# A change to a kernel

A Trainium2 kernel in Tile for eight cores. Each change is traced through the code before it is run; then its result is given, and at the end why.

## The inputs

From the reference program:

~~~python
D_MODEL = 2048
BATCH = 1
SEQ = 512
DEPTH = 1
CHUNK = 64
N_META = 16
QB = 128
N_BUCKETS = 32
MAX_DISTANCE = 128
A_HEADS = 8
A_HEAD_DIM = 128
KV_RANK = 256
IDX_HEADS = 16
IDX_DIM = 64
TOPK_MAX = 256
B_HEADS = 8
B_QK_DIM = 64
B_V_DIM = 128
A_WIDTH = A_HEADS * A_HEAD_DIM
B_WIDTH = B_HEADS * B_V_DIM
IN_SIZES = (A_WIDTH, KV_RANK, A_WIDTH, IDX_HEADS * IDX_DIM, IDX_DIM, IDX_HEADS,
            2 * B_HEADS * B_QK_DIM, 2 * B_HEADS * B_QK_DIM, B_WIDTH, B_WIDTH,
            D_MODEL, D_MODEL)
IN_WIDTH = (3 * A_WIDTH + KV_RANK + IDX_HEADS * IDX_DIM + IDX_DIM + IDX_HEADS
            - A_WIDTH + 4 * B_HEADS * B_QK_DIM + 2 * B_WIDTH + 2 * D_MODEL)
EPS = 1e-6
kernel_name = "chunk_causal_dsa_diffattn_gated_hybrid"
_drawn_inputs = setup_float32
def setup_float32(seed: int = 0) -> dict:
    key = jax.random.key(0)
    ks = jax.random.split(key, 18)
    f32 = jnp.float32
    nrm = lambda k, shape, s: jax.random.normal(k, shape, f32) * s
    L = DEPTH
    return {
        "x": nrm(ks[0], (BATCH, SEQ, D_MODEL), 1.0),
        "meta_tokens": nrm(ks[1], (N_META, D_MODEL), 1.0),
        "rel_bias": nrm(ks[2], (N_BUCKETS, A_HEADS + B_HEADS), 0.5),
        "pre_norm_w": 1.0 + nrm(ks[3], (L, D_MODEL), 0.02),
        "w_in": nrm(ks[4], (L, D_MODEL, IN_WIDTH), D_MODEL ** -0.5),
        "kv_norm_w": 1.0 + nrm(ks[5], (L, KV_RANK), 0.02),
        "w_uk": nrm(ks[6], (L, KV_RANK, A_HEADS, A_HEAD_DIM), KV_RANK ** -0.5),
        "w_uv": nrm(ks[7], (L, KV_RANK, A_HEADS, A_HEAD_DIM), KV_RANK ** -0.5),
        "idx_k_norm_w": 1.0 + nrm(ks[8], (L, IDX_DIM), 0.02),
        "idx_k_norm_b": nrm(ks[9], (L, IDX_DIM), 0.02),
        "diff_lambda": nrm(ks[10], (L, 4, B_QK_DIM), 0.1),
        "diff_subln_w": 1.0 + nrm(ks[11], (L, B_V_DIM), 0.02),
        "w_o_a": nrm(ks[12], (L, A_WIDTH, D_MODEL), A_WIDTH ** -0.5),
        "w_o_b": nrm(ks[13], (L, B_WIDTH, D_MODEL), B_WIDTH ** -0.5),
        "w_out": nrm(ks[14], (L, D_MODEL, D_MODEL), D_MODEL ** -0.5),
        "post_norm_w": 1.0 + nrm(ks[15], (L, D_MODEL), 0.02),
    }
def setup_float32(seed=0):
    import zlib
    import numpy as np
    out = dict(_drawn_inputs(seed))
    spreads = {}
    factors = {'kv_norm_w': 8.0,
     'idx_k_norm_w': 4.185,
     'idx_k_norm_b': 4.735,
     'diff_subln_w': 3.893,
     'post_norm_w': 3.881}
    for name, (base, spread) in spreads.items():
        noise = np.random.default_rng([zlib.crc32(name.encode()), seed]).standard_normal(out[name].shape)
        drawn = base * np.exp(spread * noise) if base else spread * noise
        out[name] = __import__('jax').numpy.asarray(drawn.astype(out[name].dtype))
    for name, factor in factors.items():
        out[name] = (out[name] * factor).astype(out[name].dtype)
    return out
def setup_inputs():
    return {k: jnp.asarray(v).astype(jnp.bfloat16) for k, v in setup_float32(0).items()}
~~~

## The kernel

This version passes the check below.

~~~python
import math
import numpy as np
import ml_dtypes
import concourse.bass as bass
from concourse import mybir
from concourse.replica_groups import PhysicalAddress, get_dma_mask_from_physical, logical_to_physical_core_id
BF = mybir.dt.bfloat16
F16 = mybir.dt.float16
F32 = mybir.dt.float32
ACT = mybir.ActivationFunctionType
OP = mybir.AluOpType
GROUP = [list(range(8))]
EPS = 1e-6
NEG = -1e30
T = 528
MAX8 = (("core_a", "core_b", "hbm"))
def input_shard_spec():
    return {
        "x": (None, MAX8, None),
        "w_uk": (None, None, MAX8, None),
        "w_uv": (None, None, MAX8, None),
        "w_o_a": (None, None, MAX8),
        "w_o_b": (None, None, MAX8),
        "w_out": (None, None, MAX8),
        "post_norm_w": (None, MAX8),
    }
def _onehot():
    rel = np.arange(-527, 129)
    n = np.abs(rel)
    large = 8 + np.floor(np.log(np.maximum(n, 1) / 8.0) / math.log(16.0) * 8 + 1e-9).astype(int)
    b = np.where(rel > 0, 16, 0) + np.where(n < 8, n, np.minimum(large, 15))
    oh = np.zeros((32, 656), np.float32)
    oh[b, np.arange(656)] = 1.0
    return oh.astype(ml_dtypes.bfloat16)
def _rankmask():
    m = np.zeros((8, T), np.float32)
    for c in range(8):
        m[c, 80 + 64 * c:] = NEG
    return m
def kernel(tc, ins, outs):
    with tc.sbuf_pool(name="sb", bufs=1) as sb, tc.psum_pool(name="ps", bufs=1) as ps, tc.manual_schedule():
        _body(tc, ins, outs, sb, ps)
def _body(tc, ins, outs, sb, ps):
    nc = tc.nc
    x = ins["x"]
    w_in = ins["w_in"]
    ds = bass.ds
    pe, act, dve, pool = nc.tensor, nc.scalar, nc.vector, nc.gpsimd
    c_ident = nc.inline_tensor(np.eye(128, dtype=np.float32), "c_ident")
    c_onehot = nc.inline_tensor(_onehot(), "c_onehot")
    c_rmask = nc.inline_tensor(_rankmask(), "c_rmask")
    fd = nc.dram_tensor("fd", [128, 656], BF)
    fd2 = nc.dram_tensor("fd2", [128, 656], BF)
    def mm_ps(dt=F32):
        return ps.tile([128, 512 if dt == F32 else 1024], dt, tag="mm", bufs=3, name="mmps")
    def s_ps(dt=F32):
        return ps.tile([128, 1024], dt, tag="s", bufs=2, name="sps")
    def po_ps():
        return ps.tile([128, 512], F32, tag="po", bufs=1, name="pops")
    def rsq(dst, src, n, p0, p1, w=1):
        dve.tensor_scalar(dst, src, 1.0 / n, EPS, OP.mult, OP.add)
        pool.tensor_tensor(dst, dst, mhalf[p0:p1, 0:w], OP.pow)
    kto = sb.tile([128, 2, 64], F16, tag="w1", bufs=4, name="kto")
    kto2 = sb.tile([128, 2, 64], F16, name="kto2")
    own = sb.tile([80, 2048], BF, tag="t4", bufs=1, name="own")
    nc.sync.dma_start(out=own[0:64, :], in_=x[0])
    nc.sync.dma_start(out=own[64:80, :], in_=ins["meta_tokens"][:, :])
    idf = sb.tile([128, 128], F32, name="idf")
    act.dma_start(out=idf[:], in_=c_ident[:, :])
    gin = sb.tile([16, 128], BF, name="gin")
    act.dma_start(out=gin[:], in_=ins["pre_norm_w"][0].rearrange("(k p) -> k p", p=128))
    wr = w_in[0].rearrange("(k p) c -> p k c", p=128)
    w_ck = sb.tile([128, 16, 256], BF, tag="wo", bufs=1, name="w_ck")
    nc.sync.dma_start(out=w_ck[:], in_=wr[:, :, 1024:1280])
    w_iq = []
    for c in range(4):
        w = sb.tile([128, 4, 1104], BF, tag="w2", bufs=4, name="w_iq")
        nc.sync.dma_start(out=w[:], in_=wr[:, 4 * c:4 * c + 4, 2304:3408])
        w_iq.append(w)
        if c == 1:
            pid = nc.sync.partition_id()
            rbc = sb.tile([32, 2], BF, name="rbc")
            nc.sync.dma_start(out=rbc[:, 0:1], in_=ins["rel_bias"][:, ds(pid, 1)])
            nc.sync.dma_start(out=rbc[:, 1:2], in_=ins["rel_bias"][:, ds(pid + 8, 1)])
            oneh = sb.tile([32, 656], BF, name="oneh")
            nc.sync.dma_start(out=oneh[:], in_=c_onehot[:, :])
    def win_cols(base, width):
        return w_in[0, :, ds(base + pid * width, width)].rearrange("(k p) c -> p k c", p=128)
    def w1(base, nm):
        w = sb.tile([128, 16, 128], BF, tag="w1", bufs=4, name=nm)
        nc.sync.dma_start(out=w[:], in_=win_cols(base, 128))
        return w
    def w2(src, nm):
        w = sb.tile([128, 16, 256], BF, tag="w2", bufs=4, name=nm)
        nc.sync.dma_start(out=w[:], in_=src)
        return w
    w_kb = w1(4432, "w_kb")
    w_vb = sb.tile([128, 16, 128], BF, tag="w1", bufs=4, name="w_vb")
    w_zb = sb.tile([128, 16, 128], BF, tag="w1", bufs=4, name="w_zb")
    rmask = sb.tile([64, T], F32, name="rmask")
    nc.sync.dma_start(out=rmask[:], in_=c_rmask[ds(pid, 1), :].broadcast_to([64, T]))
    scr = sb.tile([128, 8], F32, name="scr")
    dve.memset(scr[:], 0.0)
    act.activation(scr[:, 0:4], scr[:, 4:8], ACT.Exp)
    kvw = sb.tile([80, 256], BF, name="kvw")
    act.dma_start(out=kvw[:], in_=ins["kv_norm_w"][0].partition_broadcast(80))
    iknw = sb.tile([80, 64], BF, name="iknw")
    act.dma_start(out=iknw[:], in_=ins["idx_k_norm_w"][0].partition_broadcast(80))
    iknb = sb.tile([80, 64], BF, name="iknb")
    act.dma_start(out=iknb[:], in_=ins["idx_k_norm_b"][0].partition_broadcast(80))
    zeros = sb.tile([128, 512], F16, name="zeros")
    dve.memset(zeros[:], 0.0)
    onesf = sb.tile([80, 128], F32, name="onesf")
    dve.memset(onesf[:], 1.0)
    mhalf = sb.tile([128, 8], F32, name="mhalf")
    dve.memset(mhalf[:], -0.5)
    idb = sb.tile([128, 128], BF, name="idb")
    idh = sb.tile([128, 128], F16, name="idh")
    gT = sb.tile([128, 16], F32, name="gT")
    uT = sb.tile([128, 16, T], F16, tag="big", bufs=1, name="uT")
    uhl = sb.tile([128, 16, 2, 80], F16, name="uhl")
    hr64 = sb.tile([64, 8, 256], BF, name="hr64")
    KT = sb.tile([128, 4, T], F16, name="KT")
    SMr = sb.tile([64, 8, T], BF, name="SMr")
    def warm(n):
        for i in range(n):
            pe.matmul(pw_[:], zeros[:, 0:128], zeros[:], start=True, stop=True)
    with tc.collective(replica_groups=GROUP, shared_outs=[uT[:], hr64[:], KT[:], SMr[:]], sems=5) as cc:
        sem = cc.sems
        spq = s_ps()
        spk = s_ps()
        pik = spk[:, 0:512]
        pw_ = po_ps()
        for g in range(2):
            pe.matmul(spq[:, 512 * g:512 * g + 512], zeros[:, 0:128], zeros[:], start=True, stop=False, skip_group_check=True)
        warm(5)
        dve.tensor_copy(idb[:], idf[:])
        pg = mm_ps(BF)
        pe.transpose(pg[:, 0:16], gin[:], idb[0:16, 0:16])
        dve.tensor_copy(gT[:], pg[:, 0:16])
        sqa = sb.tile([80, 1056], BF, tag="L", bufs=4, name="sqa")
        sqb = sb.tile([80, 992], BF, tag="L", bufs=4, name="sqb")
        st_own = sb.tile([80, 2], F32, name="st_own")
        act.activation(sqa[:], own[:, 0:1056], ACT.Square, accum_out=st_own[:, 0:1])
        dve.tensor_tensor_reduce(sqb[:], own[:, 1056:2048], own[:, 1056:2048], 1.0, 0.0, OP.mult, OP.add, st_own[:, 1:2])
        tmpf = sb.tile([128, 4, 320], F32, tag="t5", bufs=1, name="tmpf")
        tv = [tmpf[:, c, :].rearrange("p (k f) -> p k f", k=4) for c in range(4)]
        def t1(c):
            p = mm_ps(BF)
            for k in range(4):
                pe.transpose(p[:, 80 * k:80 * k + 80], own[:, 128 * (4 * c + k):128 * (4 * c + k) + 128], idb[0:80, 0:80])
            dve.tensor_tensor(tv[c], p[:, 0:320].rearrange("p (k f) -> p k f", k=4),
                              gT[:, 4 * c:4 * c + 4].unsqueeze(2).broadcast_to([128, 4, 80]), OP.mult)
        dve.tensor_tensor(st_own[:, 0:1], st_own[:, 0:1], st_own[:, 1:2], OP.add)
        rsq(st_own[:, 0:1], st_own[:, 0:1], 2048, 0, 80)
        t1(0)
        t1(1)
        diag = sb.tile([80, 80], F32, name="diag")
        dve.tensor_scalar(diag[:], idf[0:80, 0:80], st_own[:, 0:1], None, OP.mult)
        warm(3)
        pr = mm_ps()
        pe.matmul(pr[:, 0:80], onesf[:], diag[:], start=True, stop=True)
        t1(2)
        Rb = sb.tile([128, 80], F32, name="Rb")
        dve.tensor_copy(Rb[:], pr[:, 0:80])
        warm(2)
        def t2(c):
            dve.tensor_tensor(tv[c], tv[c], Rb[:].unsqueeze(1).broadcast_to([128, 4, 80]), OP.mult)
            act.copy(uhl[:, 4 * c:4 * c + 4, 0, :], tv[c])
        t2(0)
        t1(3)
        for c in range(1, 4):
            t2(c)
        for c in range(4):
            dve.tensor_tensor(uhl[:, 4 * c:4 * c + 4, 1, :], tv[c], uhl[:, 4 * c:4 * c + 4, 0, :], OP.subtract)
        dve.tensor_copy(idh[:], idf[:])
        act.copy(uT[:, :, 0:16], uhl[:, :, 0, 64:80])
        for h in range(2):
            inc = cc.remote_dma_broadcast_einops(uT[:, 8 * h:8 * h + 8, 16:T], uhl[:, 8 * h:8 * h + 8, 0, 0:64],
                                                 remote_sem=sem[0], repeat="R p k c -> S p k (R c)")
        cc.wait_inc(sem[0], 2 * inc, acquire=[uT[:, :, 16:T]])
        pck = mm_ps()
        for hl in range(2):
            for k in range(16):
                pe.matmul(pck[0:80, 0:256], uhl[:, k, hl, :], w_ck[:, k, :], start=hl + k == 0, stop=hl + k == 16)
        st_c = sb.tile([80, 1], F32, name="st_c")
        jk = sb.tile([80, 256], F32, name="jk")
        act.activation(jk[:], pck[0:80, 0:256], ACT.Square, accum_out=st_c[:])
        rsq(st_c[:], st_c[:], 256, 0, 80)
        pk = sb.tile([80, 4, 128], F16, name="pk")
        dve.scalar_tensor_tensor(pk[:, 2:4, :].rearrange("p a b -> p (a b)"), pck[0:80, 0:256], st_c[:, 0:1], kvw[:], OP.mult, OP.mult)
        def send_keys(f0, i, src):
            p = mm_ps(F16)
            for f in range(2):
                pe.transpose(p[:, 80 * f:80 * f + 80], pk[:, f0 + f, :], idh[0:80, 0:80])
            pv = p[:, 0:160].rearrange("p (f c) -> p f c", f=2)
            dve.tensor_copy(src[:], pv[:, :, 0:64])
            act.copy(KT[:, f0:f0 + 2, 0:16], pv[:, :, 64:80])
            inc = cc.remote_dma_broadcast_einops(KT[:, f0:f0 + 2, 16:T], src[:], remote_sem=sem[i], repeat="R p f c -> S p f (R c)")
            cc.wait_inc(sem[i], inc, acquire=[KT[:, f0:f0 + 2, 16:T]])
        for c in range(4):
            for k in range(4):
                for hl in range(2):
                    pe.matmul(pik[0:80, 0:80], uhl[:, 4 * c + k, hl, :], w_iq[c][:, k, 1024:1104], start=c + k + hl == 0, stop=c + k + hl == 7)
            for R in range(8):
                for k in range(4):
                    pe.matmul(spq[:, 128 * R:128 * R + 128], w_iq[c][:, k, 128 * R:128 * R + 128],
                              uhl[:, 4 * c + k, :, 0:64], start=False, stop=c + k == 6, skip_group_check=True)
        iw2 = sb.tile([128, 8], F32, name="iw2")
        iwb = sb.tile([64, 8], F32, name="iwb")
        iwv = pik[0:64, 64:80].rearrange("p (j e h) -> p j e h", j=4, e=2)
        dve.tensor_copy(iw2[0:64, :].rearrange("p (j h) -> p j h", j=4), iwv[:, :, 0, :])
        mu = sb.tile([80, 2], F32, name="mu")
        ikc = sb.tile([80, 64], F32, name="ikc")
        dve.tensor_scalar(ikc[:], pik[0:80, 0:64], -1.0 / 64, None, OP.mult, OP.add, accum_out=mu[:, 0:1])
        dve.tensor_copy(iwb[:].rearrange("p (j h) -> p j h", j=4), iwv[:, :, 1, :])
        pi = mm_ps()
        pe.matmul(pi[64:128, 0:8], idf[0:64, 0:64], iwb[:], start=True, stop=True)
        dve.tensor_scalar(ikc[:], pik[0:80, 0:64], mu[:, 0:1], None, OP.add)
        act.activation(jk[:, 0:64], ikc[:], ACT.Square, accum_out=mu[:, 1:2])
        rsq(mu[:, 1:2], mu[:, 1:2], 64, 0, 80)
        dve.scalar_tensor_tensor(ikc[:], ikc[:], mu[:, 1:2], iknw[:], OP.mult, OP.mult)
        dve.tensor_tensor(ikc[:], ikc[:], iknb[:], OP.add)
        dve.tensor_copy(pk[:, 0, 0:64], ikc[:])
        dve.tensor_copy(pk[:, 0, 64:128], ikc[:])
        for e in range(2):
            dve.tensor_tensor(pk[:, 1, 64 * e:64 * e + 64], ikc[:], pk[:, 0, 0:64], OP.subtract)
        act.copy(iw2[64:128, :], pi[64:128, 0:8])
        rb2 = sb.tile([32, 2, 128], BF, name="rb2")
        dve.tensor_copy(rb2[:], rbc[:].unsqueeze(2).broadcast_to([32, 2, 128]))
        F = []
        for i, dr in ((1, fd), (0, fd2)):
            fsb = sb.tile([128, 656], BF, tag="fsb", bufs=2, name="fsb")
            for c0, c1 in ((0, 512), (512, 656)):
                pf = mm_ps()
                pe.matmul(pf[:, 0:c1 - c0], rb2[:, i, :], oneh[:, c0:c1], start=True, stop=True)
                act.copy(fsb[:, c0:c1], pf[:, 0:c1 - c0])
            nc.sync.dma_start(out=dr[:, :], in_=fsb[:])
            Ft = sb.tile([128, T], BF, name="F%d" % i)
            F.append(Ft)
        FB, FA = F
        send_keys(0, 2, kto)
        send_keys(2, 3, kto2)
        inc = cc.remote_dma_broadcast_einops(hr64[:], own[0:64, :].rearrange("p (s c) -> p s c", s=8),
                                             remote_sem=sem[1], rearrange="R p S c -> S p R c")
        cc.wait_inc(sem[1], inc, acquire=[hr64[:]])
        iqr = sb.tile([128, 8, 2, 64], F16, name="iqr")
        for g in range(2):
            pq = spq[:, 512 * g:512 * g + 512].rearrange("p (r h q) -> p r h q", r=4, h=2)
            iql = sb.tile([128, 4, 64], F32, tag="iql", bufs=2, name="iql")
            act.copy(iql[:], pq[:, :, 1, :])
            dve.tensor_tensor(iql[:], pq[:, :, 0, :], iql[:], OP.add)
            act.copy(iqr[:, 4 * g:4 * g + 4, 0, :], iql[:])
            dve.tensor_tensor(iqr[:, 4 * g:4 * g + 4, 1, :], iql[:], iqr[:, 4 * g:4 * g + 4, 0, :], OP.subtract)
        w_qb = sb.tile([128, 16, 128], BF, tag="w1", bufs=4, name="w_qb")
        nc.sync.dma_start(out=w_qb[:], in_=win_cols(3408, 128))
        nc.sync.dma_start(out=FB[:], in_=bass.AP(tensor=fd, offset=127, ap=[[655, 128], [1, T]]))
        nc.sync.dma_start(out=FA[:], in_=bass.AP(tensor=fd2, offset=127, ap=[[655, 128], [1, T]]))
        nc.sync.dma_start(out=w_vb[:], in_=win_cols(5456, 128))
        nc.sync.dma_start(out=w_zb[:], in_=win_cols(6480, 128))
        lp = sb.tile([128, 4, 64], BF, name="lp")
        nc.sync.dma_start(out=lp[:], in_=ins["diff_lambda"][0].partition_broadcast(128))
        slw = sb.tile([128, 128], BF, name="slw")
        nc.sync.dma_start(out=slw[:], in_=ins["diff_subln_w"][0].partition_broadcast(128))
        wuk = sb.tile([128, 2, 128], BF, name="wuk")
        nc.sync.dma_start(out=wuk[:], in_=ins["w_uk"][0, :, 0, :].rearrange("(k p) c -> p k c", p=128))
        wuv = sb.tile([128, 2, 128], BF, name="wuv")
        nc.sync.dma_start(out=wuv[:], in_=ins["w_uv"][0, :, 0, :].rearrange("(k p) c -> p k c", p=128))
        w_qa = w1(0, "w_qa")
        w_gb = w2(win_cols(9552, 256), "w_gb")
        w_za = w1(1280, "w_za")
        w_ga = w2(win_cols(7504, 256), "w_ga")
        w_o = sb.tile([128, 16, 256], BF, tag="w2", bufs=4, name="w_o")
        nc.sync.dma_start(out=w_o[:, 0:8, :], in_=ins["w_o_b"][0].rearrange("(k p) c -> p k c", p=128))
        nc.sync.dma_start(out=w_o[:, 8:16, :], in_=ins["w_o_a"][0].rearrange("(k p) c -> p k c", p=128))
        w_ou = w2(ins["w_out"][0].rearrange("(k p) c -> p k c", p=128), "w_ou")
        pw = sb.tile([128, 256], BF, name="pw")
        nc.sync.dma_start(out=pw[:], in_=ins["post_norm_w"][0].partition_broadcast(128))
        hres = sb.tile([128, 4, 256], BF, name="hres")
        for e in range(2):
            nc.sync.dma_start(out=hres[64 * e:64 * e + 64, :, :], in_=hr64[:].rearrange("p (t e) c -> p t e c", e=2)[:, :, e, :])
        qb = sb.tile([128, 512], F16, name="qb")
        kb = sb.tile([128, T], F16, name="kb")
        vb = sb.tile([128, 5, 128], F16, name="vb")
        qa = sb.tile([128, 512], F16, name="qa")
        ka = sb.tile([128, T], F16, name="ka")
        va = sb.tile([128, 5, 128], F16, name="va")
        szb = sb.tile([128, 4, 128], F16, name="szb")
        sza = sb.tile([128, 4, 128], F16, name="sza")
        sgb = sb.tile([128, 2, 512], F16, name="sgb")
        sga = sb.tile([128, 2, 512], F16, name="sga")
        later = []
        def colmm(w, done):
            p = mm_ps()
            for q in range(4):
                for k in range(4 * q, 4 * q + 4):
                    pe.matmul(p[:], w[:, k, :], uT[:, k, 16:T], start=k == 0, stop=k == 15)
                if q == 3:
                    done(p)
                yield
        def tokmm(w, done):
            p = mm_ps()
            for s in range(4):
                for k in range(16):
                    pe.matmul(p[:, 128 * s:128 * s + 128], uT[:, k, 16 + 128 * s:144 + 128 * s], w[:, k, :], start=k == 0, stop=k == 15)
                if s == 3:
                    done(p)
                yield
        def scaled(dst, sc_):
            return lambda p: act.activation(dst, p[:], ACT.Copy, scale=sc_)
        def meta_mm(fn, dst, M):
            p = mm_ps()
            for k in range(16):
                fn(p, k)
            act.copy(dst, p[0:M, 0:16] if M == 128 else p[0:16, 0:128])
        def silu2(sz):
            def done(p):
                th = sb.tile([128, 512], F16, tag="th", bufs=2, name="th")
                szf = sz[:].rearrange("p t d -> p (t d)")
                act.activation(th[:], p[:], ACT.Tanh, scale=0.5)
                act.copy(szf, p[:])
                later.append(lambda: dve.scalar_tensor_tensor(szf, th[:], 1.0, szf, OP.add, OP.mult))
            return done
        def sig(g, m):
            def done(p):
                act.activation(g[:, m, :], p[:], ACT.Tanh, scale=0.5)
                later.append(lambda: dve.tensor_scalar(g[:, m, :], g[:, m, :], 0.5, 0.5, OP.mult, OP.add))
            return done
        def flush():
            for fn in later:
                fn()
            later.clear()
        def kvA():
            p = s_ps()
            for n in range(2):
                for k in range(2):
                    pe.matmul(p[:, 512 * n:512 * n + 264], wuk[:, k, :], KT[:, 2 + k, 264 * n:264 * n + 264], start=k == 0, stop=k == 1)
            act.copy(ka[:].rearrange("p (n f) -> p n f", n=2), p[:].rearrange("p (n f) -> p n f", n=2)[:, :, 0:264])
            p = mm_ps()
            p0 = mm_ps()
            for k in range(2):
                pe.matmul(p0[0:16, 0:128], KT[:, 2 + k, 0:16], wuv[:, k, :], start=k == 0, stop=k == 1)
            for s in range(4):
                for k in range(2):
                    pe.matmul(p[:, 128 * s:128 * s + 128], KT[:, 2 + k, 16 + 128 * s:144 + 128 * s], wuv[:, k, :], start=k == 0, stop=k == 1)
            act.activation(va[:, 1:5, :].rearrange("p a b -> p (a b)"), p[:], ACT.Copy, scale=0.5)
            act.activation(va[0:16, 0, :], p0[0:16, 0:128], ACT.Copy, scale=0.5)
        def chain():
            yield from colmm(w_kb, lambda p: act.copy(kb[:, 16:T], p[:]))
            meta_mm(lambda p, k: pe.matmul(p[:, 0:16], w_kb[:, k, :], uT[:, k, 0:16], start=k == 0, stop=k == 15), kb[:, 0:16], 128)
            yield
            yield from colmm(w_qb, scaled(qb[:], 0.125))
            yield from tokmm(w_vb, lambda p: act.copy(vb[:, 1:5, :].rearrange("p a b -> p (a b)"), p[:]))
            meta_mm(lambda p, k: pe.matmul(p[0:16, 0:128], uT[:, k, 0:16], w_vb[:, k, :], start=k == 0, stop=k == 15), vb[0:16, 0, :], 16)
            yield
            yield from tokmm(w_zb, silu2(szb))
            yield from colmm(w_qa, scaled(qa[:], 128.0 ** -0.5))
            yield from tokmm(w_za, silu2(sza))
            yield from colmm(w_gb[:, :, 0:128], sig(sgb, 0))
            yield from colmm(w_gb[:, :, 128:256], sig(sgb, 1))
            yield from colmm(w_ga[:, :, 0:128], sig(sga, 0))
            yield from colmm(w_ga[:, :, 128:256], sig(sga, 1))
        it = chain()
        def f(n):
            for _ in range(n):
                next(it, None)
        acc = sb.tile([128, T], F32, name="acc")
        for j in range(4):
            sp = [s_ps(), s_ps()]
            for hp in range(2):
                for n in range(2):
                    for a, b in ((0, 0), (1, 0), (0, 1)):
                        for e in range(2):
                            pe.matmul(sp[hp][64 * e:64 * e + 64, 512 * n:512 * n + 264],
                                      iqr[64 * hp:64 * hp + 64, 2 * j + e, a, :],
                                      KT[64 * hp:64 * hp + 64, b, 264 * n:264 * n + 264],
                                      start=(a, b) == (0, 0), stop=(a, b) == (0, 1), skip_group_check=True)
            for hp in range(2):
                rl = sb.tile([128, T], F32, tag="L", bufs=4, name="rl")
                act.activation(rl[:].rearrange("p (n f) -> p n f", n=2),
                               sp[hp][:].rearrange("p (n f) -> p n f", n=2)[:, :, 0:264], ACT.Relu)
                h = 2 * j + hp
                if h == 0:
                    dve.tensor_scalar(acc[:], rl[:], iw2[:, 0:1], None, OP.mult)
                else:
                    dve.scalar_tensor_tensor(acc[:], rl[:], iw2[:, h:h + 1], acc[:], OP.mult, OP.add)
            f((0, 1, 1, 1)[j])
        fold = sb.tile([128, 64], F32, name="fold")
        dve.tensor_tensor(fold[:], idf[:, 0:64], idf[:, 64:128], OP.add)
        dve.memset(FB[0:64, 464:528], NEG)
        f(2)
        pfold = s_ps()
        for n in range(2):
            pe.matmul(pfold[0:64, 512 * n:512 * n + 264], fold[:], acc[:, 264 * n:264 * n + 264], start=True, stop=True)
        sc = sb.tile([64, T], F32, name="sc")
        stk = sb.tile([64, 8], F32, name="stk")
        pfv = pfold[0:64, :].rearrange("p (n f) -> p n f", n=2)[:, :, 0:264]
        scv = sc[:].rearrange("p (n f) -> p n f", n=2)
        dve.tensor_scalar(scv, pfv, 1.0, None, OP.mult, OP.min, accum_out=stk[:, 0:1])
        dve.tensor_tensor_reduce(sc[:], sc[:], rmask[:], 1.0, -3e38, OP.add, OP.max, stk[:, 1:2])
        dve.tensor_tensor(stk[:, 2:3], stk[:, 1:2], stk[:, 0:1], OP.subtract)
        dve.tensor_scalar(stk[:, 2:3], stk[:, 2:3], 1e-20, None, OP.max)
        dve.reciprocal(stk[:, 2:3], stk[:, 2:3])
        dve.tensor_scalar(sc[:], sc[:], stk[:, 0:1], stk[:, 2:3], OP.subtract, OP.mult)
        NST = 18
        tt = stk[:, 3:4]
        cnt = stk[:, 4:5]
        dve.memset(tt, 0.5)
        scj = sb.tile([64, T], BF, name="scj")
        state = [0]
        def count():
            dve.tensor_scalar(scj[:], sc[:], tt, None, OP.is_ge, OP.add, accum_out=cnt)
        def step(n=1):
            for _ in range(n):
                i = state[0]
                if i >= NST:
                    return
                st = 2.0 ** -(i + 2)
                dve.tensor_scalar(cnt, cnt, 131.5, 2 * st, OP.is_ge, OP.mult)
                dve.scalar_tensor_tensor(tt, cnt, -st, tt, OP.add, OP.add)
                if i < NST - 1:
                    count()
                state[0] = i + 1
        count()
        def pieces(t):
            w = 144 + 128 * t
            return [(0, w)] if w <= 512 else [(0, 264), (264, 264)]
        def soft(sps, t, Fs):
            w = 144 + 128 * t
            st = sb.tile([128, 4], F32, tag="smst", bufs=6, name="smst")
            L = sb.tile([128, T], F32, tag="L", bufs=4, name="L")
            f0 = 384 - 128 * t
            if w <= 512:
                o, i0, i1 = L[:, 0:w], sps[:, 0:w], Fs[:, f0:f0 + w]
            else:
                o = L[:].rearrange("p (n f) -> p n f", n=2)
                i0 = sps[:].rearrange("p (n f) -> p n f", n=2)[:, :, 0:264]
                i1 = Fs[:].rearrange("p (n f) -> p n f", n=2)
            dve.tensor_tensor_reduce(o, i0, i1, -1.0, 3e38, OP.add, OP.min, st[:, 0:1])
            P = sb.tile([128, T], F16, tag="P", bufs=4, name="P")
            act.activation(P[:, 0:w], L[:, 0:w], ACT.Exp, bias=st[:, 0:1], scale=-1.0, accum_out=st[:, 1:2])
            return P, st
        def pt_mm(P, t):
            pt = mm_ps(F16)
            pe.transpose(pt[0:16, 0:128], P[:, 0:16], idh[:])
            for s in range(t + 1):
                pe.transpose(pt[:, 128 + 128 * s:256 + 128 * s], P[:, 16 + 128 * s:144 + 128 * s], idh[:])
            PT = sb.tile([128, 640], F16, tag="PT", bufs=3, name="PT")
            act.copy(PT[0:16, 0:128], pt[0:16, 0:128])
            act.copy(PT[:, 128:256 + 128 * t], pt[:, 128:256 + 128 * t])
            return PT
        def pv_mm(PT, t, V, po):
            for s in range(-1, t + 1):
                kp = 16 if s < 0 else 128
                pe.matmul(po[:, 128 * t:128 * t + 128], PT[0:kp, 128 + 128 * s:256 + 128 * s], V[0:kp, s + 1, :],
                          start=s < 0, stop=s == t, skip_group_check=True)
        def b_scores(t):
            sps = [s_ps(), s_ps()]
            for n, (c0, cw) in enumerate(pieces(t)):
                for i in range(2):
                    pe.matmul(sps[i][:, 512 * n:512 * n + cw], qb[64 * i:64 * i + 64, 128 * t:128 * t + 128], kb[64 * i:64 * i + 64, c0:c0 + cw],
                              start=True, stop=True)
            return sps
        pob = po_ps()
        f(4)
        sps = b_scores(0)
        step()
        lj = sb.tile([128, 64], F32, name="lj")
        ls = sb.tile([128, 4], F32, name="ls")
        dve.tensor_tensor_reduce(lj[:], lp[:, 0, :], lp[:, 1, :], 1.0, 0.0, OP.mult, OP.add, ls[:, 0:1])
        dve.tensor_tensor_reduce(lj[:], lp[:, 2, :], lp[:, 3, :], 1.0, 0.0, OP.mult, OP.add, ls[:, 1:2])
        act.activation(ls[:, 2:4], ls[:, 0:2], ACT.Exp)
        nlam = sb.tile([128, 1], F32, name="nlam")
        dve.tensor_tensor(nlam[:], ls[:, 3:4], ls[:, 2:3], OP.subtract)
        dve.tensor_scalar(nlam[:], nlam[:], -0.2, None, OP.add)
        rB = sb.tile([128, 4], F32, name="rB")
        f(3)
        for t in range(4):
            w = 144 + 128 * t
            step()
            P1, s1 = soft(sps[0], t, FB)
            step()
            P2, s2 = soft(sps[1], t, FB)
            step()
            f(1)
            if t < 3:
                sps = b_scores(t + 1)
            dve.reciprocal(s2[:, 2:3], s2[:, 1:2])
            dve.reciprocal(rB[:, t:t + 1], s1[:, 1:2])
            dve.scalar_tensor_tensor(s2[:, 3:4], s2[:, 2:3], s1[:, 1:2], nlam[:], OP.mult, OP.mult)
            step()
            dve.scalar_tensor_tensor(P1[:, 0:w], P2[:, 0:w], s2[:, 3:4], P1[:, 0:w], OP.mult, OP.add)
            f(2)
            PT = pt_mm(P1, t)
            f(2)
            pv_mm(PT, t, vb, pob)
            if t < 3:
                flush()
        step(NST)
        dve.tensor_scalar(tt, tt, -(2.0 ** -(NST + 1)), None, OP.add)
        SM = sb.tile([64, T], BF, name="SM")
        dve.tensor_scalar(SM[:], sc[:], tt, NEG, OP.is_lt, OP.mult)
        inc = cc.remote_dma_broadcast_einops(SMr[:], SM[:], remote_sem=sem[4], repeat="R p f -> S p R f")
        cc.wait_inc(sem[4], inc, acquire=[SMr[:]])
    gbr = sb.tile([128, 8, 512], BF, name="gbr")
    gar_t = sb.tile([128, 2, 8, 256], BF, tag="wo", bufs=1, name="gar")
    gar = [gar_t[:, h, :, :] for h in range(2)]
    mixr = [sb.tile([128, 16, 256], BF, name="mixr%d" % h) for h in range(2)]
    gated = [sb.tile([128, 512], BF, name="gated%d" % i) for i in range(2)]
    gT_ = [sb.tile([128, 512], BF, name="gT%d" % i) for i in range(2)]
    def gate_T(i, t0, t1):
        p = mm_ps(BF)
        for t in range(t0, t1):
            pe.transpose(p[:, 128 * t:128 * t + 128], gated[i][:, 128 * t:128 * t + 128], idb[:])
        act.copy(gT_[i][:, 128 * t0:128 * t1], p[:, 128 * t0:128 * t1])
    sto = [sb.tile([128, 1], F32, name="sto%d" % t) for t in range(4)]
    str_ = [sb.tile([128, 8, 1], F32, name="str%d" % t) for t in range(4)]
    finr = [sb.tile([128, 2048], BF, tag="w1", bufs=4, name="finr") for t in range(4)]
    with tc.collective(replica_groups=GROUP, shared_outs=[gbr[:], gar_t[:], mixr[0][:], mixr[1][:]] + [a[:] for a in str_ + finr], sems=13) as cc:
        sem = cc.sems
        def a_scores(t):
            sp = s_ps()
            for n, (c0, cw) in enumerate(pieces(t)):
                pe.matmul(sp[:, 512 * n:512 * n + cw], qa[:, 128 * t:128 * t + 128], ka[:, c0:c0 + cw], start=True, stop=False, skip_group_check=True)
                for e in range(2):
                    pe.matmul(sp[64 * e:64 * e + 64, 512 * n:512 * n + cw], idb[0:64, 0:64], SMr[:, 2 * t + e, c0:c0 + cw],
                              start=False, stop=e == 1, skip_group_check=True)
            P, st = soft(sp, t, FA)
            dve.reciprocal(st[:, 2:3], st[:, 1:2])
            return P, st
        kvA()
        sq4 = sb.tile([128, 4], F32, name="sq4")
        oj = sb.tile([128, 512], BF, name="oj")
        for t in range(4):
            act.activation(oj[:, 128 * t:128 * t + 128], pob[:, 128 * t:128 * t + 128], ACT.Square, accum_out=sq4[:, t:t + 1])
        rB2 = sb.tile([128, 4], F32, name="rB2")
        dve.tensor_tensor(rB2[:], rB[:], rB[:], OP.mult)
        dve.tensor_tensor(sq4[:], sq4[:], rB2[:], OP.mult)
        rsq(sq4[:], sq4[:], 128, 0, 128, 4)
        dve.tensor_tensor(sq4[:], sq4[:], rB[:], OP.mult)
        flush()
        szw = sb.tile([128, 4, 128], F16, name="szw")
        dve.tensor_tensor(szw[:], szb[:], slw[:].unsqueeze(1).broadcast_to([128, 4, 128]), OP.mult)
        dve.tensor_scalar(szw[:], szw[:], 0.4, None, OP.mult)
        for t in range(4):
            dve.scalar_tensor_tensor(gated[0][:, 128 * t:128 * t + 128], pob[:, 128 * t:128 * t + 128], sq4[:, t:t + 1], szw[:, t, :], OP.mult, OP.mult)
        f(3)
        A0 = a_scores(0)
        A1 = a_scores(1)
        gate_T(0, 0, 4)
        inc = cc.remote_dma_broadcast_einops(gbr[:], gT_[0][:], remote_sem=sem[0], repeat="R p f -> S p R f")
        cc.wait_inc(sem[0], inc, acquire=[gbr[:]])
        poa = po_ps()
        def a_gate(t, st):
            dve.scalar_tensor_tensor(gated[1][:, 128 * t:128 * t + 128], poa[:, 128 * t:128 * t + 128], st[:, 2:3], sza[:, t, :], OP.mult, OP.mult)
        def a_send(h):
            gate_T(1, 2 * h, 2 * h + 2)
            inc = cc.remote_dma_broadcast_einops(gar[h], gT_[1][:, 256 * h:256 * h + 256], remote_sem=sem[1 + h], repeat="R p f -> S p R f")
            cc.wait_inc(sem[1 + h], inc, acquire=[gar[h]])
        mb = sb.tile([128, 2, 512], F32, tag="t5", bufs=1, name="mb")
        def y_b(m):
            p = mm_ps()
            for k in range(8):
                pe.matmul(p[:], w_o[:, k, 128 * m:128 * m + 128], gbr[:, k, :], start=k == 0, stop=k == 7)
            dve.tensor_tensor(mb[:, m, :], p[:], sgb[:, m, :], OP.mult)
        mix = [sb.tile([128, 2, 256], BF, name="mix%d" % h) for h in range(2)]
        def y_a(h):
            c = slice(256 * h, 256 * h + 256)
            for m in range(2):
                p = mm_ps()
                for k in range(8):
                    pe.matmul(p[:, 0:256], w_o[:, 8 + k, 128 * m:128 * m + 128], gar[h][:, k, :], start=k == 0, stop=k == 7)
                ma = sb.tile([128, 256], F32, tag="ma", bufs=2, name="ma")
                dve.tensor_tensor(ma[:], p[:, 0:256], sga[:, m, c], OP.mult)
                dve.tensor_tensor(mix[h][:, m, :], mb[:, m, c], ma[:], OP.add)
            inc = cc.remote_dma_broadcast_einops(mixr[h][:], mix[h][:], remote_sem=sem[3 + h], repeat="R p m c -> S p (R m) c")
            cc.wait_inc(sem[3 + h], inc, acquire=[mixr[h][:]])
        f(1)
        PT0 = pt_mm(A0[0], 0)
        f(1)
        pv_mm(PT0, 0, va, poa)
        a_gate(0, A0[1])
        A2 = a_scores(2)
        PT1 = pt_mm(A1[0], 1)
        f(1)
        pv_mm(PT1, 1, va, poa)
        a_gate(1, A1[1])
        A3 = a_scores(3)
        PT2 = pt_mm(A2[0], 2)
        f(1)
        a_send(0)
        pv_mm(PT2, 2, va, poa)
        a_gate(2, A2[1])
        PT3 = pt_mm(A3[0], 3)
        f(4)
        pv_mm(PT3, 3, va, poa)
        a_gate(3, A3[1])
        flush()
        y_b(0)
        a_send(1)
        flush()
        f(100)
        flush()
        y_b(1)
        y_a(0)
        y_a(1)
        osb = sb.tile([128, 4, 256], F32, tag="t4", bufs=1, name="osb")
        rso = sb.tile([128, 4], F32, name="rso")
        def out_mm(t):
            p = mm_ps()
            for k in range(16):
                pe.matmul(p[:, 0:256], mixr[t // 2][:, k, 128 * (t % 2):128 * (t % 2) + 128], w_ou[:, k, :], start=k == 0, stop=k == 15)
            j = sb.tile([128, 256], F32, tag="oj2", bufs=2, name="oj2")
            act.activation(j[:], p[:, 0:256], ACT.Square, accum_out=sto[t][:])
            dve.tensor_tensor(osb[:, t, :], p[:, 0:256], pw[:], OP.mult)
            inc = cc.remote_dma_broadcast_einops(str_[t][:], sto[t][:], remote_sem=sem[5 + t], repeat="R p f -> S p R f")
            cc.wait_inc(sem[5 + t], inc, acquire=[str_[t][:]])
        def to_rank0(t):
            for arm in tc.SwitchCoreId([mybir.EngineType.Pool, mybir.EngineType.SP], n=256):
                rank = arm.logical % 8
                base = arm.logical - rank
                root = logical_to_physical_core_id(base, arm.node_id_4)
                me = logical_to_physical_core_id(arm.logical, arm.node_id_4)
                if rank == 0:
                    n = sum(bin(get_dma_mask_from_physical(logical_to_physical_core_id(base + q, arm.node_id_4), root)).count("1") for q in range(1, 8))
                    cc.wait_inc(sem[9 + t], n, acquire=[finr[t][:]])
                    nc.sync.dma_start(out=outs[0][0, 128 * t:128 * t + 128, :], in_=finr[t][:])
                else:
                    pa = PhysicalAddress.from_phys(root, node_id=arm.node_id_4)
                    cc.remote_dma(finr[t][:, 256 * rank:256 * rank + 256], finr[t][:, 0:256], remote_sem=sem[9 + t],
                                  pid=pa.pnc, routing_id=pa.rid, dma_engine_mask=get_dma_mask_from_physical(me, root))
        def finish(t):
            dve.tensor_reduce(rso[:, t:t + 1], str_[t][:].rearrange("p r f -> p f r"), mybir.AxisListType.X, OP.add)
            rsq(rso[:, t:t + 1], rso[:, t:t + 1], 2048, 0, 128)
            dve.scalar_tensor_tensor(finr[t][:, 0:256], osb[:, t, :], rso[:, t:t + 1], hres[:, t, :], OP.mult, OP.add)
            to_rank0(t)
        out_mm(0)
        out_mm(1)
        finish(0)
        out_mm(2)
        finish(1)
        out_mm(3)
        finish(2)
        finish(3)
~~~

## The check

Each version is built for the chip and then run in the instruction-level simulator with its race detector on. The run must end, and the outputs must be finite and agree with the reference within bounds. A version can fail by a data race, a semaphore race, a deadlock, NaN or inf, wrong values, a read of memory that it has not written, or a refusal by the build. The simulator fills memory that was never written with NaN and refuses most reads of bytes that still belong to an earlier tile. Tile gives a tile its slot at its first write; tiles of one tag take their slots in the order in which the code first writes them, while other ready work may be reordered; a deadlock over slots is found when the kernel is built.

## Change 1, to the kernel above

~~~diff
--- before.py
+++ after.py
@@ -71,7 +71,6 @@
     act.dma_start(out=gin[:], in_=ins["pre_norm_w"][0].rearrange("(k p) -> k p", p=128))
     wr = w_in[0].rearrange("(k p) c -> p k c", p=128)
     w_ck = sb.tile([128, 16, 256], BF, tag="wo", bufs=1, name="w_ck")
-    nc.sync.dma_start(out=w_ck[:], in_=wr[:, :, 1024:1280])
     w_iq = []
     for c in range(4):
         w = sb.tile([128, 4, 1104], BF, tag="w2", bufs=4, name="w_iq")
@@ -179,16 +178,7 @@
             inc = cc.remote_dma_broadcast_einops(uT[:, 8 * h:8 * h + 8, 16:T], uhl[:, 8 * h:8 * h + 8, 0, 0:64],
                                                  remote_sem=sem[0], repeat="R p k c -> S p k (R c)")
         cc.wait_inc(sem[0], 2 * inc, acquire=[uT[:, :, 16:T]])
-        pck = mm_ps()
-        for hl in range(2):
-            for k in range(16):
-                pe.matmul(pck[0:80, 0:256], uhl[:, k, hl, :], w_ck[:, k, :], start=hl + k == 0, stop=hl + k == 16)
-        st_c = sb.tile([80, 1], F32, name="st_c")
-        jk = sb.tile([80, 256], F32, name="jk")
-        act.activation(jk[:], pck[0:80, 0:256], ACT.Square, accum_out=st_c[:])
-        rsq(st_c[:], st_c[:], 256, 0, 80)
         pk = sb.tile([80, 4, 128], F16, name="pk")
-        dve.scalar_tensor_tensor(pk[:, 2:4, :].rearrange("p a b -> p (a b)"), pck[0:80, 0:256], st_c[:, 0:1], kvw[:], OP.mult, OP.mult)
         def send_keys(f0, i, src):
             p = mm_ps(F16)
             for f in range(2):
@@ -210,6 +200,7 @@
         iwb = sb.tile([64, 8], F32, name="iwb")
         iwv = pik[0:64, 64:80].rearrange("p (j e h) -> p j e h", j=4, e=2)
         dve.tensor_copy(iw2[0:64, :].rearrange("p (j h) -> p j h", j=4), iwv[:, :, 0, :])
+        jk = sb.tile([80, 256], F32, name="jk")
         mu = sb.tile([80, 2], F32, name="mu")
         ikc = sb.tile([80, 64], F32, name="ikc")
         dve.tensor_scalar(ikc[:], pik[0:80, 0:64], -1.0 / 64, None, OP.mult, OP.add, accum_out=mu[:, 0:1])
@@ -240,10 +231,6 @@
             F.append(Ft)
         FB, FA = F
         send_keys(0, 2, kto)
-        send_keys(2, 3, kto2)
-        inc = cc.remote_dma_broadcast_einops(hr64[:], own[0:64, :].rearrange("p (s c) -> p s c", s=8),
-                                             remote_sem=sem[1], rearrange="R p S c -> S p R c")
-        cc.wait_inc(sem[1], inc, acquire=[hr64[:]])
         iqr = sb.tile([128, 8, 2, 64], F16, name="iqr")
         for g in range(2):
             pq = spq[:, 512 * g:512 * g + 512].rearrange("p (r h q) -> p r h q", r=4, h=2)
@@ -253,6 +240,7 @@
             act.copy(iqr[:, 4 * g:4 * g + 4, 0, :], iql[:])
             dve.tensor_tensor(iqr[:, 4 * g:4 * g + 4, 1, :], iql[:], iqr[:, 4 * g:4 * g + 4, 0, :], OP.subtract)
         w_qb = sb.tile([128, 16, 128], BF, tag="w1", bufs=4, name="w_qb")
+        nc.sync.dma_start(out=w_ck[:], in_=wr[:, :, 1024:1280])
         nc.sync.dma_start(out=w_qb[:], in_=win_cols(3408, 128))
         nc.sync.dma_start(out=FB[:], in_=bass.AP(tensor=fd, offset=127, ap=[[655, 128], [1, T]]))
         nc.sync.dma_start(out=FA[:], in_=bass.AP(tensor=fd2, offset=127, ap=[[655, 128], [1, T]]))
@@ -277,8 +265,6 @@
         pw = sb.tile([128, 256], BF, name="pw")
         nc.sync.dma_start(out=pw[:], in_=ins["post_norm_w"][0].partition_broadcast(128))
         hres = sb.tile([128, 4, 256], BF, name="hres")
-        for e in range(2):
-            nc.sync.dma_start(out=hres[64 * e:64 * e + 64, :, :], in_=hr64[:].rearrange("p (t e) c -> p t e c", e=2)[:, :, e, :])
         qb = sb.tile([128, 512], F16, name="qb")
         kb = sb.tile([128, T], F16, name="kb")
         vb = sb.tile([128, 5, 128], F16, name="vb")
@@ -290,6 +276,7 @@
         sgb = sb.tile([128, 2, 512], F16, name="sgb")
         sga = sb.tile([128, 2, 512], F16, name="sga")
         later = []
+        due = []
         def colmm(w, done):
             p = mm_ps()
             for q in range(4):
@@ -326,9 +313,11 @@
                 act.activation(g[:, m, :], p[:], ACT.Tanh, scale=0.5)
                 later.append(lambda: dve.tensor_scalar(g[:, m, :], g[:, m, :], 0.5, 0.5, OP.mult, OP.add))
             return done
-        def flush():
-            for fn in later:
+        def flush(everything=False):
+            due.extend(later if everything else [])
+            for fn in due:
                 fn()
+            due[:] = [] if everything else later
             later.clear()
         def kvA():
             p = s_ps()
@@ -345,11 +334,30 @@
                     pe.matmul(p[:, 128 * s:128 * s + 128], KT[:, 2 + k, 16 + 128 * s:144 + 128 * s], wuv[:, k, :], start=k == 0, stop=k == 1)
             act.activation(va[:, 1:5, :].rearrange("p a b -> p (a b)"), p[:], ACT.Copy, scale=0.5)
             act.activation(va[0:16, 0, :], p0[0:16, 0:128], ACT.Copy, scale=0.5)
+        pk_c = []
+        def ckv():
+            p = mm_ps()
+            for hl in range(2):
+                for k in range(16):
+                    pe.matmul(p[0:80, 0:256], uhl[:, k, hl, :], w_ck[:, k, :], start=hl + k == 0, stop=hl + k == 16)
+                    if k == 7:
+                        yield
+                if hl:
+                    st_c = sb.tile([80, 1], F32, name="st_c")
+                    act.activation(jk[:], p[0:80, 0:256], ACT.Square, accum_out=st_c[:])
+                    pk_c.append((p, st_c))
+                yield
+        def ckv_norm():
+            p, st_c = pk_c[0]
+            rsq(st_c[:], st_c[:], 256, 0, 80)
+            step()
+            dve.scalar_tensor_tensor(pk[:, 2:4, :].rearrange("p a b -> p (a b)"), p[0:80, 0:256], st_c[:, 0:1], kvw[:], OP.mult, OP.mult)
         def chain():
             yield from colmm(w_kb, lambda p: act.copy(kb[:, 16:T], p[:]))
             meta_mm(lambda p, k: pe.matmul(p[:, 0:16], w_kb[:, k, :], uT[:, k, 0:16], start=k == 0, stop=k == 15), kb[:, 0:16], 128)
             yield
             yield from colmm(w_qb, scaled(qb[:], 0.125))
+            yield from ckv()
             yield from tokmm(w_vb, lambda p: act.copy(vb[:, 1:5, :].rearrange("p a b -> p (a b)"), p[:]))
             meta_mm(lambda p, k: pe.matmul(p[0:16, 0:128], uT[:, k, 0:16], w_vb[:, k, :], start=k == 0, stop=k == 15), vb[0:16, 0, :], 16)
             yield
@@ -474,7 +482,9 @@
         dve.tensor_tensor(nlam[:], ls[:, 3:4], ls[:, 2:3], OP.subtract)
         dve.tensor_scalar(nlam[:], nlam[:], -0.2, None, OP.add)
         rB = sb.tile([128, 4], F32, name="rB")
-        f(3)
+        f(5)
+        step()
+        ckv_norm()
         for t in range(4):
             w = 144 + 128 * t
             step()
@@ -485,19 +495,25 @@
             f(1)
             if t < 3:
                 sps = b_scores(t + 1)
+            if t == 0:
+                send_keys(2, 3, kto2)
+                inc = cc.remote_dma_broadcast_einops(hr64[:], own[0:64, :].rearrange("p (s c) -> p s c", s=8),
+                                                     remote_sem=sem[1], rearrange="R p S c -> S p R c")
+                cc.wait_inc(sem[1], inc, acquire=[hr64[:]])
             dve.reciprocal(s2[:, 2:3], s2[:, 1:2])
             dve.reciprocal(rB[:, t:t + 1], s1[:, 1:2])
             dve.scalar_tensor_tensor(s2[:, 3:4], s2[:, 2:3], s1[:, 1:2], nlam[:], OP.mult, OP.mult)
             step()
             dve.scalar_tensor_tensor(P1[:, 0:w], P2[:, 0:w], s2[:, 3:4], P1[:, 0:w], OP.mult, OP.add)
-            f(2)
+            f(2 if t < 3 else 4)
             PT = pt_mm(P1, t)
             f(2)
             pv_mm(PT, t, vb, pob)
-            if t < 3:
-                flush()
+            flush()
         step(NST)
         dve.tensor_scalar(tt, tt, -(2.0 ** -(NST + 1)), None, OP.add)
+        for e in range(2):
+            nc.sync.dma_start(out=hres[64 * e:64 * e + 64, :, :], in_=hr64[:].rearrange("p (t e) c -> p t e c", e=2)[:, :, e, :])
         SM = sb.tile([64, T], BF, name="SM")
         dve.tensor_scalar(SM[:], sc[:], tt, NEG, OP.is_lt, OP.mult)
         inc = cc.remote_dma_broadcast_einops(SMr[:], SM[:], remote_sem=sem[4], repeat="R p f -> S p R f")
@@ -538,7 +554,7 @@
         dve.tensor_tensor(sq4[:], sq4[:], rB2[:], OP.mult)
         rsq(sq4[:], sq4[:], 128, 0, 128, 4)
         dve.tensor_tensor(sq4[:], sq4[:], rB[:], OP.mult)
-        flush()
+        flush(True)
         szw = sb.tile([128, 4, 128], F16, name="szw")
         dve.tensor_tensor(szw[:], szb[:], slw[:].unsqueeze(1).broadcast_to([128, 4, 128]), OP.mult)
         dve.tensor_scalar(szw[:], szw[:], 0.4, None, OP.mult)
@@ -558,11 +574,13 @@
             inc = cc.remote_dma_broadcast_einops(gar[h], gT_[1][:, 256 * h:256 * h + 256], remote_sem=sem[1 + h], repeat="R p f -> S p R f")
             cc.wait_inc(sem[1 + h], inc, acquire=[gar[h]])
         mb = sb.tile([128, 2, 512], F32, tag="t5", bufs=1, name="mb")
-        def y_b(m):
-            p = mm_ps()
-            for k in range(8):
-                pe.matmul(p[:], w_o[:, k, 128 * m:128 * m + 128], gbr[:, k, :], start=k == 0, stop=k == 7)
-            dve.tensor_tensor(mb[:, m, :], p[:], sgb[:, m, :], OP.mult)
+        def y_b(h):
+            c = slice(256 * h, 256 * h + 256)
+            for m in range(2):
+                p = mm_ps()
+                for k in range(8):
+                    pe.matmul(p[:, 0:256], w_o[:, k, 128 * m:128 * m + 128], gbr[:, k, c], start=k == 0, stop=k == 7)
+                dve.tensor_tensor(mb[:, m, c], p[:, 0:256], sgb[:, m, c], OP.mult)
         mix = [sb.tile([128, 2, 256], BF, name="mix%d" % h) for h in range(2)]
         def y_a(h):
             c = slice(256 * h, 256 * h + 256)
@@ -595,14 +613,14 @@
         f(4)
         pv_mm(PT3, 3, va, poa)
         a_gate(3, A3[1])
-        flush()
+        flush(True)
+        f(1)
+        a_send(1)
+        f(100)
+        flush(True)
         y_b(0)
-        a_send(1)
-        flush()
-        f(100)
-        flush()
+        y_a(0)
         y_b(1)
-        y_a(0)
         y_a(1)
         osb = sb.tile([128, 4, 256], F32, tag="t4", bufs=1, name="osb")
         rso = sb.tile([128, 4], F32, name="rso")
~~~

### Trace

1. Hunks in order.
 - The early `w_ck` load goes (tag "wo", bufs=1). The early `pck` product, `st_c`, `jk` and the write of `pk[:, 2:4, :]` go too.
 - `jk` is created later.
 - `send_keys(2, 3, kto2)` (`sem[3]`) and the `hr64` broadcast (`sem[1]`) leave their early place. The `w_ck` load reappears ahead of the `w_qb` load on the SP queue.
 - The `hres` DMAs leave the SP block.
 - `due` and a two-stage `flush` appear.
 - Generators `ckv`, `ckv_norm` and a place in `chain` (four more yields, tag "mm", bufs=3) appear.
 - `f(3)` becomes `f(5)`; `step()` and `ckv_norm()` follow.
 - Sends land in t == 0. `f(2)` becomes `f(4)` at t = 3, and `flush()` runs at every t.
 - `hres` DMAs land after the loop.
 - `flush(True)` appears at three places. `y_b` is split by column halves, and `a_send(1)` moves ahead of it.

2. Does every name exist when used? `jk` is first written by `act.activation(jk[:, 0:64], ...)`, below its new `sb.tile` line. `ckv` writes `jk[:]` in full later on the same engine, and nothing reads it. `ckv_norm` calls `step`, defined further down but bound before the call after `f(5)`. `st_c` is made inside `ckv` and carried by `pk_c`. Closed.

3. Yields of `chain`, numbered: kb 1-4, meta 5, qb 6-9, ckv 10-13, vb 14-17, meta 18, zb 19-22, qa 23-26, za 27-30, sgb0 31-34, sgb1 35-38, sga0 39-42, sga1 43-46.
 Calls: the j loop gives 0+1+1+1 = 3; `f(2)` reaches 5; `f(4)` reaches 9, so `b_scores(0)` has `qb` and `kb`. `f(5)` reaches 14, so `pk_c` is filled at yield 13 and `ckv_norm` finds `pk_c[0]`.
 t=0: `f(1)` 15, `f(2)` 17, `f(2)` 19. `pv_mm(PT, 0, vb, pob)` needs `vb[0:16, 0]` from 18 and `vb[:, 1]` from 17, so both are written.
 t=1: 20, 22, 24. t=2: 25, 27, 29. t=3: 30, 34, 36.

4. The accumulation in `ckv`: start is `hl + k == 0`, only (0,0). Stop is `hl + k == 16`, only (1,15), because hl=0 ends at 15. All of 10-13 falls in one `f(5)`, and the tile owns its bank. `uhl` is untagged and never rewritten. The `w_ck` DMA is traced before these matmuls. Values match the removed block.

5. Can tag "mm" run out with `p` held from 10 until `ckv_norm`? Live then are the ckv tile and the vb tile from 14, two of three slots. Nothing else with tag "mm" is written before the `scalar_tensor_tensor` that reads `p`.
 At t=0: vb tile plus the `send_keys` tile. Then vb finishes at 17, and the `pt` tile and the meta tile follow, with earlier ones drained by copies already issued.
 Entering the second collective: sgb1 is half done (36), plus `p` and `p0` of `kvA`, exactly three. All three drain: `p`, `p0` by ACT copies, sgb1 by `f(3)`. No fourth is asked for in between. No cycle.

6. Is a tagged SBUF slot caught by the later work? Tag "wo": `w_ck` is last read at yield 13; `gar_t` opens with the second collective, later.
 Tag "w1": first writes run `w_kb`, `kto`, `w_qb`, `w_vb`, `w_zb`, `w_qa`, `w_za`, then four `finr`. The four `finr` are in `shared_outs` of the second collective, so they need all weight slots free by then. `w_za` is last read at yield 30, the t=3 `f(1)`, inside the first collective. Had the count stopped at 29, perhaps this would be a cycle; 30 closes it with the line `f(1)`.
 Tag "t4": `own` is now read by the late `hr64` send; `osb` is first written in `out_mm(0)`, far later.

7. SP order: the new `w_ck` load waits for no slot. `w_zb`, `w_qa` and `w_za` between them wait for the slots of `w_kb`, `kto` and `w_qb`, each consumed by work that needs no later SP load. `w_gb`, `w_ga`, `w_o` and `w_ou` take the `w_iq` slots, finished before the j loop. The `hres` DMAs now sit behind all of these, so their wait on `hr64` blocks no weight load.

8. Late `send_keys(2, 3, kto2)`: who writes `pk[:, 2:4, :]`? `ckv_norm`, before the t loop. Transposes are issued after `b_scores(1)`, whose two "s" slots free when the t=0 `soft` calls have read `sps`, issued earlier on DVE. DVE then copies to `kto2`. No loop.
 Peers may write `KT[:, 2:4, 16:T]` while the j loop reads `KT[64 * hp:..., b, ...]`. There b is 0 or 1, so bytes differ. The local `act.copy` touches columns 0:16 only. The first reader of rows 2:4 is `kvA`, after `wait_inc(sem[3], ...)`.

9. Semaphores: `sem[0]`, `[2]`, `[3]`, `[1]`, `[4]` each still serve one wait, with sems=5. Every core issues each send before the matching wait, in the same order. The page on DMA gives each in-flight transfer its own semaphore as the safe form; that holds here. `hr64` is acquired at t=0 and read by SP after the loop; `hres` is read in `finish`.

10. Does `flush` lose or repeat an entry? The szb entry appears at 22 (t=1), moves to `due`, and runs at t=2. sza (30) and sgb0 (34) appear in t=3 and sit in `due`; `flush(True)` after `kvA` runs them, ahead of `a_gate`. szb has run before `szw` reads it. `due[:] = [] if everything else later` copies before `later.clear()`. Tag "th" has two slots and two uses, so no wait there.

11. Second collective: `f(3)` reaches 39 (sgb1 complete), then 40, 41, 42, 43, and `f(4)` meets 46 and stops. `flush(True)` runs sgb1, sga0 and sga1 once each, before `y_b(0)`, which now reads both m halves of `sgb`.
 `y_b(h)` writes `mb[:, m, c]` for both m; `y_a(h)` reads the same c. `a_send(1)` reads `gated[1][:, 256:512]`, written by `a_gate(2)` and `a_gate(3)`. Operands of the products in `y_b` and `y_a` are PSUM plus SBUF on DVE, one PSUM input each.

12. Threshold steps: one, then two new, then sixteen, 19 calls against NST = 18. `if i >= NST: return` absorbs the excess. The bisection result is unchanged.

13. Weighing: no fault followed to failure. The riskiest new access is the deferred `w_za` and `w_ck` use against the slots of `finr` and `gar_t`; yield 30 in t=3 and yield 13 close it. How the collective issues its sends is not in the printed lines. The forecast is a pass.

Verdict before the run: it passes the check (chance of passing: 87 in 100).

### Result

The version passed the check.

## Why change 1 passed

A near version read memory that it had not written, or went out of bounds:

~~~text
concourse.bass_interp.WorkerFailure: Worker process crashed during simulation: 1 (exit code 1), 2 (exit code 1), 3 (exit code 1), 4 (exit code 1), 5 (exit code 1), 6 (exit code 1), 7 (exit code 1), 8 (exit code 1)
Worker 1 raised RuntimeError: Attempt to read data for sbuf tensor hr64_153 (id: 34) accessed memory that's uninitialized
(The other workers' errors are in this exception's `raised`, and on stderr.)
~~~

From that version to this one:

~~~diff
--- before.py
+++ after.py
@@ -266,6 +266,4 @@
         nc.sync.dma_start(out=pw[:], in_=ins["post_norm_w"][0].partition_broadcast(128))
         hres = sb.tile([128, 4, 256], BF, name="hres")
-        for e in range(2):
-            nc.sync.dma_start(out=hres[64 * e:64 * e + 64, :, :], in_=hr64[:].rearrange("p (t e) c -> p t e c", e=2)[:, :, e, :])
         qb = sb.tile([128, 512], F16, name="qb")
         kb = sb.tile([128, T], F16, name="kb")
@@ -515,4 +513,6 @@
         step(NST)
         dve.tensor_scalar(tt, tt, -(2.0 ** -(NST + 1)), None, OP.add)
+        for e in range(2):
+            nc.sync.dma_start(out=hres[64 * e:64 * e + 64, :, :], in_=hr64[:].rearrange("p (t e) c -> p t e c", e=2)[:, :, e, :])
         SM = sb.tile([64, T], BF, name="SM")
         dve.tensor_scalar(SM[:], sc[:], tt, NEG, OP.is_lt, OP.mult)
~~~

The place most easily broken is the copy into `hres` from `hr64`. The change moves the `hr64` broadcast and `cc.wait_inc(sem[1], inc, acquire=[hr64[:]])` from before the `w_qb` load to t == 0 of the score loop. The deciding rule is about that declaration: `cc.wait_inc` holds no engine by default, and of this core's accesses of the `acquire=` buffer only the later ones wait for the count. A read written earlier does not wait for the count.

Here the two `hres` DMAs stand after the loop, below `step(NST)`, so the declaration precedes them and they wait for the peers' slices.

The near version left those DMAs after `hres = sb.tile(...)`, ahead of broadcast and declaration. Its message, "sbuf tensor hr64_153 ... accessed memory that's uninitialized", names the buffer read too early; those DMAs are the reader, since no other line reads `hr64` and moving them is the only difference. In the earlier passing kernel the same DMA lines were safe because the broadcast and declaration stood before them.

The later first read of `KT[:, 2:4, :]` keeps the same order: `kvA()` follows the acquire on `sem[3]`. That the near version would copy stale `hr64` bytes on a chip was not run.

The trace in hindsight. The forecast was right. Step 9 decided it: "`hr64` is acquired at t=0 and read by SP after the loop". Step 13 ranked another access as riskiest.

Step 9 is false in "gives each in-flight transfer its own semaphore as the safe form; that holds here": `sem[0]` counts two broadcasts of `uT`, and is right because the declared count is their total, `2 * inc`.

Step 6's "this would be a cycle" at 29 rests on a guess about when `finr` takes its slots; not run. Step 1 is false in calling `ckv_norm` a generator: it has no `yield` and is called outright after `f(5)`. The yields (46), the 19 `step()` calls ahead of `step(NST)` and the flush order recount correctly. The pass settles the slot doubts over tags "mm" and "w1", since a deadlock over slots is found when the kernel is built.

To carry over. When a broadcast and its `cc.wait_inc(..., acquire=[...])` are moved later in a kernel, check that every read of the acquired buffer is also written after the declaration, DMAs on other queues included.
